# A change to a kernel

A Trainium2 kernel in Tile. Each change is traced through the code before it is run; then its result is given, and at the end why.

## The inputs

From the reference program:

~~~python
D_MODEL = 1024
BATCH = 1
SEQ = 1024
DEPTH = 2
GRID_W = 64
CTX_LEN = 256
EPS = 1e-6
D_FF = 4 * D_MODEL
N_MOD = 6
NA_HEADS = 8
NA_HEAD_DIM = D_MODEL // 16
NA_WIDTH = NA_HEADS * NA_HEAD_DIM
NA_KH = 8
NA_KW = 16
LRU_WIDTH = D_MODEL // 2
LRU_HEADS = 8
LRU_BLOCK = LRU_WIDTH // LRU_HEADS
LRU_CONV = 4
LRU_C = 8.0
GLA_HEADS = 4
GLA_DK = D_MODEL // 16
GLA_DV = D_MODEL // 8
GLA_KEY = GLA_HEADS * GLA_DK
GLA_VAL = GLA_HEADS * GLA_DV
GLA_RANK = 16
GLA_TAU = 16.0
GLA_CHUNK = 64
GQA_HEADS = 8
GQA_KV_HEADS = 2
GQA_HEAD_DIM = D_MODEL // 16
GQA_Q = GQA_HEADS * GQA_HEAD_DIM
GQA_KV = GQA_KV_HEADS * GQA_HEAD_DIM
Q_BLOCK = 128
ROPE_THETA = 10000.0
EVEN_IN = 3 * NA_WIDTH + 2 * LRU_WIDTH
EVEN_SPLITS = (NA_WIDTH, 2 * NA_WIDTH, 3 * NA_WIDTH, 3 * NA_WIDTH + LRU_WIDTH)
ODD_IN = 2 * GLA_KEY + 2 * GLA_VAL + 2 * GLA_RANK + GQA_Q + 2 * GQA_KV
kernel_name = 'hybrid_natten_rglru_gla_gqa_prefix'
F32 = jnp.float32
~~~

The reference program's inputs, by name, type and shape:

~~~text
x: float32 [1, 1024, 1024]
c: float32 [1, 1024]
ctx: float32 [1, 256, 1024]
c_ctx: float32 [1024]
norm1_w: float32 [2, 1024]
norm2_w: float32 [2, 1024]
w_mod: float32 [2, 1024, 6144]
b_mod: float32 [2, 6144]
w_ff1: float32 [2, 1024, 4096]
w_ff2: float32 [2, 4096, 1024]
w_in_even: float32 [1, 1024, 2560]
na_rpb: float32 [1, 8, 15, 31]
lru_conv_w: float32 [1, 4, 512]
lru_conv_b: float32 [1, 512]
lru_wa: float32 [1, 2, 8, 64, 64]
lru_ba: float32 [1, 2, 512]
lru_wx: float32 [1, 2, 8, 64, 64]
lru_bx: float32 [1, 2, 512]
lru_lambda: float32 [1, 2, 512]
w_out_even: float32 [1, 1024, 1024]
w_in_odd: float32 [1, 1024, 2336]
gla_wa2: float32 [1, 2, 16, 256]
gla_ba: float32 [1, 2, 256]
gla_norm_w: float32 [1, 128]
gqa_q_norm_w: float32 [1, 64]
gqa_k_norm_w: float32 [1, 64]
w_out_odd: float32 [1, 1024, 1024]
final_norm_w: float32 [1024]
~~~

## The kernel

This version passes the check below. Parts that the changes do not touch are left out, as marked.

~~~python
from contextlib import ExitStack
from itertools import chain
import numpy as np
import concourse.bass as bass
import concourse.tile as tile
from concourse import mybir
from concourse._compat import with_exitstack
F32 = mybir.dt.float32
F32R = mybir.dt.float32r
I32 = mybir.dt.int32
AF = mybir.ActivationFunctionType
OP = mybir.AluOpType
# ... lines 13 to 20 left out
CH = [(0, 512), (512, 512), (1024, 256)]
R_N1, R_N2, R_FN, R_CW, R_CB, R_BA, R_BX, R_LAM, R_GB, R_GN, R_QN, R_KN, R_END = (
    0, 16, 32, 40, 56, 60, 68, 76, 84, 88, 89, 90, 91)
class Emit:
    def __init__(self, ctx, tc, A, out, dbg):
# ... lines 26 to 29 left out
        self.sp = e(tc.tile_pool(name="slots", bufs=45))
# ... lines 31 to 34 left out
        self.dp = e(tc.tile_pool(name="scratch", bufs=1, space=DRAM))
# ... lines 36 to 38 left out
        self.bg = []
# ... lines 40 to 60 left out
        st = self.fp.tile([128] + list(shape), F32, name=self.nm("wst"), tag="ws")
# ... lines 62 to 64 left out
        st, shape = self.wstate[i]
# ... lines 66 to 68 left out
        self.nc.gpsimd.tensor_tensor(lo, st, hi.bitcast(F32), op=OP.subtract)
        self.wstate[i] = (hi, lo)
    def w_ahead(self, n_split, n_dma):
        end = len(self.wplan)
        while self.wsp < min(end, self.wpos + n_split):
# ... lines 74 to 76 left out
        self.w_load(min(self.wsp + n_dma, self.wpos + n_split + n_dma))
# ... lines 78 to 81 left out
    def w_take(self, key, n_split=1, n_dma=2):
        assert self.wplan[self.wpos][0] == key, (key, self.wplan[self.wpos][0])
        i = self.wpos
        self.w_ahead(1, 0)
        self.wpos += 1
        self.w_ahead(n_split, n_dma)
        return self.wstate.pop(i)
# ... lines 89 to 93 left out
    def split(self, hi, lo, src, scale=None):
        if scale is None:
            self.nc.scalar.copy(hi, src)
            self.nc.vector.tensor_tensor(lo, src, hi.bitcast(F32), op=OP.subtract)
        else:
            self.nc.scalar.activation(hi, src, AF.Copy, scale=scale)
            self.nc.vector.scalar_tensor_tensor(lo, src, scale, hi.bitcast(F32),
                                                op0=OP.mult, op1=OP.subtract)
class Act:
    def __init__(self, E, nk, ctx=True):
        self.E, self.t, self.nk = E, {}, nk
# ... lines 105 to 113 left out
    def both(self, k, c, lo=0, n=None):
        n = n or CH[c][1]
        return self.part(k, c, 0)[:, lo:lo + n], self.part(k, c, 1)[:, lo:lo + n]
class Res:
    def __init__(self, E, nk, ctx=True):
        self.lat = [E.S([128, 1024], name="hl") for _ in range(nk)]
        self.ctx = [E.S([128, 4, 256], name="hc") for _ in range((nk + 3) // 4)] if ctx else None
# ... lines 121 to 124 left out
    E.ident = E.C([128, 128], name="ident")
# ... lines 126 to 129 left out
    E.cs = E.C([128, 8, 32], name="cs")
    nc.gpsimd.memset(E.cs, 0.0)
    E.eps = E.C([128, 1], name="eps")
# ... lines 133 to 135 left out
    E.ones = E.C([128, 128], F32R, name="ones")
# ... lines 137 to 141 left out
    E.mod = [E.C([128, 6, 8, 2], name=f"mod{l}") for l in range(2)]
    E.gain = {}
# ... lines 144 to 163 left out
    E.par = E.C([128, R_END], name="par")
    E.bm = E.C([128, 96], name="bm")
# ... lines 166 to 173 left out
class Mods:
    def __init__(self, E, passes, ahead):
        self.E, self.plan, self.ahead = E, [p + (k,) for p in passes for k in range(KT)], ahead
        self.got, self.n = [], 0
    def load(self, n):
        wm = self.E.A["w_mod"]
        while self.n < min(n, len(self.plan)):
# ... lines 181 to 188 left out
            self.got.append(w)
            self.n += 1
    def run(self):
        E, nc = self.E, self.E.nc
        for i, (kind, l, j, k) in enumerate(self.plan):
# ... lines 194 to 214 left out
            for f in range(2):
                src = pt[:, f * 128:f * 128 + 128].rearrange("p (g w) -> p g w", w=32)[:, :, 0:2]
                if kind == "b":
                    dst = m[:, j].rearrange("p (g f) v -> p g f v", f=2)[:, :, f]
                    b = bm[:, j].rearrange("p (g f) -> p g f", f=2)[:, :, f:f + 1]
                    nc.vector.tensor_tensor(dst, src, b.to_broadcast([128, 4, 2]), op=OP.add)
                else:
                    for i in range(2):
                        dst = m[:, i, 4 * j:4 * j + 4].rearrange("p (g f) v -> p g f v", f=2)[:, :, f]
                        b = bm[:, i, 4 * j:4 * j + 4].rearrange("p (g f) -> p g f", f=2)[:, :, f:f + 1]
                        nc.vector.tensor_tensor(dst, src[:, 2 * i:2 * i + 2], b.to_broadcast([128, 2, 2]), op=OP.add)
# ... lines 226 to 233 left out
        E.gain[l, which] = E.C([128, 8, 2], name="gain")
# ... lines 235 to 238 left out
def mod_part(E, src, r, u, k, c, gain, shift):
    nc = E.nc
    v = 0 if c < 2 else 1
    f = E.T([128, CH[c][1]])
    hi, lo = u.part(k, c, 0), u.part(k, c, 1)
    nc.vector.scalar_tensor_tensor(f, src, gain[:, k, v:v + 1], r, op0=OP.mult, op1=OP.mult)
# ... lines 245 to 249 left out
def start(E):
    nc = E.nc
    E.h_d = E.dp.tile([8, 128, 1280], F32, name="h_d")
    xs = [E.S([128, 1024], name="x") for _ in range(10)]
    for i in range(10):
        src = E.A["x"][0, i * 128:i * 128 + 128] if i < 8 else E.A["ctx"][0, i * 128 - 1024:i * 128 - 896]
        nc.sync.dma_start(xs[i], src)
# ... lines 257 to 266 left out
    for c, (t0, n) in enumerate(CH):
# ... lines 268 to 282 left out
    for c, (t0, n) in enumerate(CH):
# ... lines 284 to 291 left out
    for half in range(2):
        for _ in range(9):
            next(mods)
        if half == 0:
            E.w_ahead(2, 0)
        drain(pipe([mod_part(E, raw.part(k, c), rb[0][:, c * 512:c * 512 + 512] if c < 2 else rb[1], u, k, c,
                             E.gain[0, 0], E.mod[0][:, 0])
                    for c in range(3) for k in range(4 * half, 4 * half + 4)], 1))
# ... lines 300 to 304 left out
def proj_fm(E, w, u, cs, done):
    for c in cs:
        n = CH[c][1]
        ps = E.P()
        for k in range(KT):
            E.mm3(ps[:, :n], (w[0][:, k, :], w[1][:, k, :]), u.both(k, c), k == 0, k == KT - 1)
            if k % 2 and k < KT - 1:
                yield
        g = done(c, n, ps)
        if g is not None:
            E.bg.append(g)
        yield
def col_units(key, ap, c0, n):
    return [((key, i), ap[:, c0 + i * 128:c0 + i * 128 + 128].rearrange("(k p) o -> p k o", p=128), [8, 128])
            for i in range(n)]
def run(g):
    while True:
        try:
            next(g)
# ... lines 324 to 330 stand in the diff
def pipe(gens, gap):
    live, n, todo = [], 0, list(gens)
    while live or todo:
        if todo and n % gap == 0:
            live.append(todo.pop(0))
        live = [g for g in live if next(g, "end") != "end"]
        n += 1
        yield
def drain(g):
    for _ in g:
        pass
def lru_setup(E):
    nc = E.nc
    lam = E.par[:, R_LAM:R_LAM + 8]
    y, z, q, s = (E.Y([128, 8]) for _ in range(4))
    nc.vector.tensor_scalar(y, lam, -1.0, None, op0=OP.mult)
    nc.vector.tensor_tensor(y, y, lam, op=OP.max)
# ... lines 348 to 359 left out
    E.n8 = E.C([128, 8], name="n8")
    E.p4 = E.C([128, 8], name="p4")
    nc.vector.tensor_scalar(E.n8, s, -8.0, None, op0=OP.mult)
    nc.vector.tensor_scalar(E.p4, s, 4.0, None, op0=OP.mult)
    E.gw = []
    for half in range(2):
        f = E.S([128, 2, 2, 2, 128], name="gwf")
        nc.gpsimd.memset(f, 0.0)
        for jj in range(2):
            for d in range(2):
                for g, nm in enumerate(("lru_wa", "lru_wx")):
                    for hh in range(2):
                        h = (half * 2 + jj) * 2 + hh
                        nc.sync.dma_start(f[hh * 64:hh * 64 + 64, jj, d, g, hh * 64:hh * 64 + 64],
                                          E.A[nm][0, d, h])
        E.gw.append(f)
def lru_tile(E, j, xl, gl, ct, o_d):
# ... lines 377 to 392 left out
    R, I, A, CD = ([E.S(sh, name="lru") for _ in range(2)] for sh in ([128, 1024],) * 3 + ([128, 4, 256],))
    for d in range(2):
        dst = [[R[d][:, 0:512], R[d][:, 512:1024], CD[d][:, 0]], [I[d][:, 0:512], I[d][:, 512:1024], CD[d][:, 2]]]
        for g in (1, 0):
            b = E.par[:, (R_BA, R_BX)[g] + d * 4 + j:(R_BA, R_BX)[g] + d * 4 + j + 1]
            for c in range(3):
                n = CH[c][1]
                ps = E.P()
                nc.tensor.matmul(ps[:, :n], gw[:, d, g, :], xp[c], start=True, stop=True)
                nc.scalar.activation(dst[g][c], ps[:, :n], AF.Sigmoid, bias=b)
# ... lines 403 to 422 left out
        yield
        f = slice(None, None, -1) if d else slice(None)
        last = cd[:, 3, 0:1] if d else cd[:, 3, 255:256]
        v.tensor_tensor_scan(cd[:, 3, f], cd[:, 1, f], cd[:, 2, f], 0.0, op0=OP.mult, op1=OP.add)
        v.tensor_tensor_scan(r[:, f], a[:, f], i[:, f], last, op0=OP.mult, op1=OP.add)
        yield
    yield
    yield
    ys = ((R[0], R[1], gl), (CD[0][:, 3], CD[1][:, 3], ct[:, 1]))
    for y, y1, g in ys:
        nc.gpsimd.tensor_tensor(y, y, y1, op=OP.add)
    yield
    for y, y1, g in ys:
        nc.gpsimd.tensor_tensor(y, y, g, op=OP.mult)
    yield
    for c in range(3):
        n = CH[c][1]
# ... lines 440 to 446 stand in the diff
    d = E.dp.tile([128, 135], F32, name="rpb_d")
    z = E.T([128, 135])
    nc.vector.memset(z, 0.0)
    nc.sync.dma_start(d, z)
    for h in range(8):
        nc.sync.dma_start(bass.AP(tensor=d.tensor, offset=d.offset + h * 17 * 127 + 127 + 48,
                                  ap=[[127, 15], [1, 31]]), E.A["na_rpb"][0, h])
    E.rpb_d = d
    E.m1 = E.C([128, 64], name="m1")
    nc.sync.dma_start(E.m1, E.A["k_na_mask"])
    E.m2 = E.S([128, 640], name="m2")
    nc.sync.dma_start(E.m2, E.A["k_na_mask2"])
def na_head_load(E, h, qk_d, v_d):
    nc = E.nc
    j, o = h // 2, (h % 2) * 64
    hd = {}
    for i in range(2):
        q = E.S([128, 1024], F32R, name="qst")
        for z in range(2):
            nc.sync.dma_start(q.bitcast(F32)[z * 64:z * 64 + 64], qk_d[0][j][i, o:o + 64, 0:1024])
# ... lines 467 to 470 left out
    for i in range(2):
        nc.sync.dma_start(k.bitcast(F32)[i * 64:i * 64 + 64], qk_d[1][j][i, o:o + 64, 0:1024])
        nc.sync.dma_start(x.bitcast(F32)[i * 64:i * 64 + 64, 2], qk_d[1][j][i, o:o + 64, 1024:1280])
        for z in range(2):
            nc.sync.dma_start(x.bitcast(F32)[z * 64:z * 64 + 64, i], qk_d[0][j][i, o:o + 64, 1024:1280])
    nc.sync.dma_start(v.bitcast(F32), v_d[h // 4, 0:8, :, h % 4 * 128:h % 4 * 128 + 128].rearrange("t p v -> p t v"))
    nc.sync.dma_start(x.bitcast(F32)[:, 3].rearrange("p (t v) -> p t v", t=2),
                      v_d[h // 4, 8:10, :, h % 4 * 128:h % 4 * 128 + 128].rearrange("t p v -> p t v"))
# ... lines 479 to 499 left out
class AttnUnit:
    def __init__(self, E, qs, pieces, vtiles, soft, groups, o_ps, fin=None):
        self.E, self.qs, self.pieces, self.vtiles, self.soft = E, qs, pieces, vtiles, soft
# ... lines 503 to 505 left out
    def scores(self):
        E, nc = self.E, self.E.nc
        pss = []
        for piece in self.pieces:
# ... lines 510 to 516 left out
            pss.append(ps)
        self.ss = [E.S([128, n], name="sc") if n > 512 else E.T([128, n], name="sc") for n in self.groups]
        self.st = E.Y([128, 8], name="st")
        self.nm = self.soft(pss, self.ss, self.st)
# ... lines 521 to 524 left out
        nc, st = self.E.nc, self.st
# ... lines 526 to 528 left out
        for s, n in zip(self.ss, self.groups):
            nc.gpsimd.tensor_tensor(s, s, st[:, 7:8].to_broadcast([128, n]), op=OP.mult)
        self.cols = [s[:, o:o + 128] for s, n in zip(self.ss, self.groups) for o in range(0, n, 128)]
        self.pts = []
    def turn(self, b):
        E, nc = self.E, self.E.nc
        m = min(4, self.nt - 4 * b)
        ps = E.P()
        for t in range(m):
            nc.tensor.transpose(ps[:, t * 128:t * 128 + 128], self.cols[4 * b + t], E.ident)
        pt = E.S([128, m, 2, 128], F32R, name="pt")
        src = ps[:, :m * 128].rearrange("p (t q) -> p t q", q=128)
        nc.scalar.copy(pt[:, :, 0], src)
        nc.vector.tensor_tensor(pt[:, :, 1], src, pt.bitcast(F32)[:, :, 0], op=OP.subtract)
        self.pts.append(pt)
    def values(self):
        o_ps = self.o_ps()
# ... lines 546 to 552 stand in the diff
    while True:
        live = [next(units, None)] + live[:-1]
        if not any(live) and not later:
            return
        u, a, b, c = live[0], live[1], live[lag], live[lag + 1]
        if u:
            u.scores()
        if a:
            a.norm()
        if u:
            u.nm = u.nm()
        if later:
            later.pop(0)()
        if live[-1] and live[-1].fin:
            later += [lambda: None, live[-1].fin()]
        if b:
            for i in range(b.nb):
                b.turn(i)
        if u:
# ... lines 572 to 577 stand in the diff
    nc = E.nc
    a = slice(64 * parity, 64 * parity + 64)
    b = slice(64 - 64 * parity, 128 - 64 * parity)
    t = E.T([128, 512])
    nc.scalar.copy(t[a], ps[b])
    nc.vector.tensor_tensor(t[a], ps[a], t[a], op=OP.add)
    v = t[a].rearrange("p (u s q) -> p u s q", u=2, s=2)
    if not flip:
        nc.gpsimd.tensor_tensor(dst.rearrange("p (u q) -> p u q", u=2), v[:, :, 0], v[:, :, 1], op=OP.add)
        return
    for i in range(2):
        w = v[:, i].rearrange("p s (r q) -> p s r q", q=64)
        d = dst[:, i * 128:i * 128 + 128].rearrange("p (r q) -> p r q", q=64)[:, :, ::-1]
        nc.gpsimd.tensor_tensor(d, w[:, 0], w[:, 1], op=OP.add)
class Pair:
    def __init__(self, E):
        self.E, self.ps = E, None
# ... lines 595 to 634 left out
def na_attention(E, qk_d, v_d, O, head, fill=None):
    heads = {0: head}
# ... lines 637 to 639 left out
    def head_units(h):
        j, par = h // 2, h % 2
        if par == 0:
            ol[j] = (E.S([128, 1024], name="ol"), E.T([128, 256], name="oc"))
        hd = heads.pop(h)
        def fin(pair, m):
            def f():
                rows = slice(par * 64, par * 64 + 64)
                if m < 8:
                    attn_out(E, pair.ps, par, ol[j][0][rows, (m - 1) * 128:(m + 1) * 128], True)
                else:
                    attn_out(E, pair.ps, par, ol[j][1][rows, :])
                return lambda: rest(m)
            return f
        def rest(m):
            if par == 1 and m in (3, 7, 9):
                c = (3, 7, 9).index(m)
                src = ol[j][0][:, c * 512:c * 512 + 512] if c < 2 else ol[j][1]
                E.split(O.part(j, c, 0), O.part(j, c, 1), src)
        for m in range(8):
            if m == 2 and h + 1 < 8:
                heads[h + 1] = na_head_load(E, h + 1, qk_d, v_d)
            if m >= 4 and h + 1 < 8:
                na_head_mask(E, heads[h + 1], m - 4)
            if m % 2 == 0:
                pair = Pair(E)
            yield na_unit(E, h, m, hd, pair.part(m % 2), fin(pair, m) if m % 2 else None)
# ... lines 667 to 673 stand in the diff
        if nm == "v":
            for i in range(2):
                E.w_plan([((nm, j, i), wi[i * 512:(i + 1) * 512, c0:c0 + 256].rearrange("(k p) o -> p k o", p=128),
                           [4, 256])])
        else:
            E.w_plan([((nm, j), wi[:, c0:c0 + 128].rearrange("(k p) o -> p k o", p=128), [8, 128])])
    for c in (0, 2, 1):
        E.w_plan(col_units(("wo", c), E.A["w_out_even"][0], 0, 8))
M0_ORDER = ([(nm, c0 + j * 128, j) for j in range(4) for nm, c0 in (("x", 1536), ("g", 2048))]
            + [("v", 1024, 0), ("v", 1280, 1)]
            + [(nm, c0 + j * 128, j) for j in range(4) for nm, c0 in (("q", 0), ("k", 512))])
def mixer0(E, u, st):
    nc = E.nc
    o_d = [E.dp.tile([4, 128, 2, n], F32, name=E.nm("o_d")) for _, n in CH]
    qk_d = [[E.dp.tile([2, 128, 1280], F32, name=E.nm("qk_d")) for _ in range(4)] for _ in range(2)]
    v_d = E.dp.tile([2, 10, 128, 512], F32, name="v_d")
    xg = {}
    E.lrus = []
    def step_lru(n=1):
        for _ in range(n):
            while E.lrus and next(E.lrus[0], "end") == "end":
                E.lrus.pop(0)
    def sink(nm, j):
        if nm == "x":
            xg[j] = [E.S([128, 1024], name="xl"), None, E.S([128, 4, 256], name="ct")]
        elif nm == "g":
            xg[j][1] = E.S([128, 1024], name="gl")
        def done(c, n, ps):
            if nm in "xg":
                i = "xg".index(nm)
                dst = xg[j][i][:, c * 512:c * 512 + 512] if c < 2 else xg[j][2][:, i]
                if nm == "x":
                    nc.scalar.copy(dst, ps[:, :n])
                else:
                    nc.scalar.activation(dst, ps[:, :n], AF.Gelu_apprx_tanh)
            else:
                t = E.S([128, 2, n], F32R, name="qks")
                hi, lo, src = t[:, 0], t[:, 1], ps[:, :n]
                if nm == "q" and c < 2:
# ... lines 713 to 720 stand in the diff
    for half in range(2):
        for c in range(3):
            n = CH[c][1]
            for k in range(4 * half, 4 * half + 4):
                for i in range(2):
                    if k == 0:
                        acc[i, c] = E.P()
                    E.mm3(acc[i, c][:, :n], (first[i][0][:, k], first[i][1][:, k]), u.both(k, c), k == 0, k == KT - 1)
        next(st, None)
    for i, (nm, _, j) in enumerate(M0_ORDER[:2]):
        done = sink(nm, j)
        for c in range(3):
            done(c, CH[c][1], acc.pop((i, c)))
    del first
    next(st, None)
    lru_setup(E)
# ... lines 737 to 743 stand in the diff
            for k in range(KT):
                E.mm3(ps[:, :256], u.both(k, c, o, 128), (wv[k // 4][0][:, k % 4], wv[k // 4][1][:, k % 4]),
                      k == 0, k == KT - 1)
                if k == 3:
# ... lines 748 to 764 stand in the diff
    na_attention(E, qk_d, v_d, O, head, fill)
    drain(fill)
    for k in range(4, 8):
        for c in range(2):
            nc.sync.dma_start(O.tile(k, c).bitcast(F32), o_d[c][k - 4])
    for kk in range(2, 4):
        nc.sync.dma_start(O.tile(2 * kk, 2).bitcast(F32),
                          o_d[2][2 * kk - 4:2 * kk - 2].rearrange("k p i t -> p k i t"))
    return O
def load_res(E, ctx=True):
    h = Res(E, 8, ctx)
    nc = E.nc
    for k in range(8):
        nc.sync.dma_start(h.lat[k], E.h_d[k, :, 0:1024])
    if ctx:
        for i in range(2):
            nc.sync.dma_start(h.ctx[i], E.h_d[i * 4:i * 4 + 4, :, 1024:1280].rearrange("k p t -> p k t"))
    return h
def twice(g):
    while next(g, "end") != "end":
        next(g, None)
        yield
def step(g, n=1):
    for _ in range(n):
        if g is not None:
            next(g, None)
def out_proj(E, l, O, h, c, fill=None):
# ... lines 792 to 794 left out
    for n in range(8):
        w = E.w_take((("wo", c), n), 2, 2)
# ... lines 797 to 799 left out
        for _ in proj_fm(E, w, O, [c], done):
            step(fill)
def rms_bcast(E, tiles, n, ones, inv, lag=3):
# ... lines 803 to 814 left out
    for _ in range(lag):
# ... lines 816 to 825 left out
def norm_mod(E, h, u, c, gain, shift):
    n = CH[c][1]
    r = yield from rms_bcast(E, [h.part(k, c) for k in range(KT)], n, E.ones, 1.0 / D)
    yield from pipe([mod_part(E, h.part(k, c), r, u, k, c, gain, shift) for k in range(KT)], 1)
def ff_ops(cs, G=2, lead=False):
    ops = []
    n = 32 // G
    for g in range(n):
        for c in cs:
            ops.append((1, g, c))
            prev = (g, cs[cs.index(c) - 1]) if c != cs[0] else (g - 1, cs[-1])
            if prev[0] >= 0:
                ops.append((2,) + prev)
    ops.append((2, n - 1, cs[-1]))
# ... lines 840 to 850 left out
def ff_plan(E, l, ops, G=2):
    w1, w2 = E.A["w_ff1"][l], E.A["w_ff2"][l]
    seen = set()
    for kind, g, _ in ops:
        if (kind, g) in seen:
            continue
        seen.add((kind, g))
        for i in range(g * G, g * G + G):
            if kind == 1:
                ap, shape = w1[:, i * 128:(i + 1) * 128].rearrange("(k p) o -> p k o", p=128), [8, 128]
            else:
                ap, shape = w2[i * 128:(i + 1) * 128, :], [1024]
            E.w_plan([((f"w{kind}", l, i), ap, shape)])
def ff(E, l, u, h, ops, G=2, fill=None, after=None):
    nc = E.nc
    gate = E.mod[l][:, 5]
    hid, W = {}, {}
    fills = [fill] if fill is not None else []
# ... lines 869 to 874 stand in the diff
                fills.pop(0)
    def ff1(g, c):
        n = CH[c][1]
        for i in range(G):
            w = W[1, g][i]
            ps = E.P()
            for k in range(KT):
                E.mm3(ps[:, :n], (w[0][:, k], w[1][:, k]), u.both(k, c), k == 0, k == KT - 1)
            r = E.T([128, n])
            nc.scalar.activation(r, ps[:, :n], AF.Relu)
            nc.gpsimd.tensor_tensor(r, r, r, op=OP.mult)
# ... lines 886 to 892 stand in the diff
        for o in range(8):
            ps = E.P()
            for i in range(G):
                w, t = W[2, g][i], hid[g, c, i]
                E.mm3(ps[:, :n], (w[0][:, o * 128:o * 128 + 128], w[1][:, o * 128:o * 128 + 128]),
                      (t[:, 0], t[:, 1]), i == 0, i == G - 1)
# ... lines 899 to 905 stand in the diff
    def need(i):
        if i < len(ops) and ops[i][:2] not in W:
            kind, g, _ = ops[i]
            E.w_ahead(G, 0)
            W[kind, g] = [E.w_take((f"w{kind}", l, g * G + j), 0, 0) for j in range(G)]
            E.w_load(E.wpos + 2)
    need(0)
    for i, (kind, g, c) in enumerate(ops):
        need(i + 1)
        if i + 1 == len(ops):
            E.w_ahead(2, 2)
        (ff1, ff2)[kind - 1](g, c)
        if last[kind, g] == i:
            del W[kind, g]
# ... lines 920 to 925 stand in the diff
    nc = E.nc
    b = E.T([128, 128])
    nc.vector.memset(b, 0.0)
    for h in range(2):
        nc.vector.memset(b[h * 64:h * 64 + 64, h * 64:h * 64 + 64], 1.0)
    E.blk = E.C([128, 128], F32R, name="blk")
    nc.vector.tensor_copy(E.blk, b)
def head_norm(E, ps, n, w, c, cosin, put):
    nc = E.nc
    f = E.S([128, n], name="hf")
    nc.scalar.copy(f, ps[:, :n])
    r = yield from rms_bcast(E, [f], n, E.blk, 1.0 / 64, 6)
    nc.vector.scalar_tensor_tensor(f, f, w, r, op0=OP.mult, op1=OP.mult)
    if cosin is not None:
        cos, sin = (t[:, c * 512:c * 512 + 512] for t in cosin)
        g = E.S([128, n], name="hg")
        nc.vector.stream_shuffle(g, f, [(i + 16) % 32 for i in range(32)])
# ... lines 943 to 949 left out
def gqa_unit(E, q, kl, kc, vl, vc, m, o_ps, fin):
# ... lines 951 to 953 left out
    def soft(pss, ss, st):
        for i in range(3):
            n = 512 if i < 2 else 256
            dst = ss[0][:, i * 512:i * 512 + 512] if i < 2 else ss[1]
            nc.vector.tensor_scalar(dst, pss[i][:, :n], 1.0, None, op0=OP.mult, op1=OP.max,
# ... lines 959 to 966 left out
def gqa_load(E, q_d, h):
    j, o = h // 2, (h % 2) * 64
    q = []
    for i in range(2):
# ... lines 971 to 973 left out
        q.append(t)
    return q
def gqa_attention(E, q_d, q0, kl, kc, vl, vc, O, fill=None):
    heads = {0: q0}
    ol = {}
    def units():
        for h in range(8):
            j, par, g = h // 2, h % 2, h // 4
            if par == 0:
                ol[j] = E.S([128, 1024], name="ol")
            q = heads.pop(h)
            for m in range(8):
                if m == 2 and h + 1 < 8:
                    heads[h + 1] = gqa_load(E, q_d, h + 1)
                if m % 2 == 0:
                    pair = Pair(E)
                yield gqa_unit(E, q, kl[g], kc[g], vl[g], vc[g], m, pair.part(m % 2),
                               fin(pair, m, j, par) if m % 2 else None)
    def fin(pair, m, j, par):
        def f():
            attn_out(E, pair.ps, par, ol[j][par * 64:par * 64 + 64, (m - 1) * 128:(m + 1) * 128])
            return lambda: rest(m, j, par)
        return f
    def rest(m, j, par):
# ... lines 998 to 1004 stand in the diff
    gl, el = E.S([128, 1024], name="gl"), E.S([128, 1024], name="el")
    if d == 0:
        R["cx"] = E.S([128, 4, 256], name="cx")
    gc, ec = R["cx"][:, 2 * d], R["cx"][:, 2 * d + 1]
    part = lambda t, tc, c: t[:, c * 512:c * 512 + 512] if c < 2 else tc
    for c in range(3):
        n = CH[c][1]
        ps = E.P()
        nc.tensor.matmul(ps[:, :n], R["wa2"][:, d, j * 128:j * 128 + 128], part(R["lr"], R["lrc"], c),
                         start=True, stop=True)
        nc.scalar.activation(part(el, ec, c), ps[:, :n], AF.Abs, bias=b)
        nc.vector.tensor_scalar(part(gl, gc, c), ps[:, :n], b, 0.0, op0=OP.add, op1=OP.min)
        yield
    for t in (el, ec):
        nc.scalar.activation(t, t, AF.Exp, scale=-1.0)
    yield
    for t in (el, ec):
        nc.scalar.activation(t, t, AF.Ln, bias=1.0)
    yield
    nc.vector.tensor_tensor(gl, gl, el, op=OP.subtract)
    nc.vector.tensor_tensor(gc, gc, ec, op=OP.subtract)
# ... lines 1026 to 1028 left out
    for src, dst, o, nch in ((gl, el, 0, 8), (gc, ec, 8, 2)):
        for i in range(nch):
            s = slice(i * 128, i * 128 + 128)
            nc.vector.tensor_tensor_scan(dst[:, s][:, rev], R["ones"], src[:, s][:, rev], 0.0,
                                         op0=OP.mult, op1=OP.add)
        v = dst.rearrange("p (c t) -> p c t", t=128)
        nc.vector.tensor_copy(dec[:, 0, o:o + nch], v[:, :, mid])
        nc.vector.tensor_copy(dec[:, 1, o:o + nch], v[:, :, last])
        yield
    nc.vector.tensor_tensor(dec[:, 2], dec[:, 1], dec[:, 0], op=OP.subtract)
    for dst, o, nch in ((el, 0, 8), (ec, 8, 2)):
        v = dst.rearrange("p (c t) -> p c t", t=128)
        nc.vector.tensor_tensor(v, v, dec[:, 0, o:o + nch, None].to_broadcast([128, nch, 128]), op=OP.subtract)
    nc.scalar.activation(dec, dec, AF.Exp, scale=1.0 / 16)
    nc.scalar.activation(gl, el, AF.Exp, scale=1.0 / 16)
    nc.scalar.activation(el, el, AF.Exp, scale=-1.0 / 16)
    nc.scalar.activation(ec, ec, AF.Exp, scale=-1.0 / 16)
    yield
# ... lines 1047 to 1058 stand in the diff
    def batch(chs):
        m = len(chs)
        ps = E.P()
        for i, ch in enumerate(chs):
            src = el[:, ch * 128:ch * 128 + 128] if ch < 8 else ec[:, (ch - 8) * 128:(ch - 8) * 128 + 128]
            nc.tensor.transpose(ps[:, i * 128:i * 128 + 128], src, E.ident)
        yield
        kt = E.T([128, 512])
        nc.scalar.copy(kt[:, :m * 128], ps[:, :m * 128])
        yield
        pu = E.P()
        for i, ch in enumerate(chs):
            for h in range(2):
                nc.tensor.matmul(pu[64 * h:64 * h + 64, i * 128:i * 128 + 128],
                                 kt[:, i * 128 + 64 * h:i * 128 + 64 * h + 64],
                                 v[ch][:, (2 * j + h) * 128:(2 * j + h) * 128 + 128], start=True, stop=True)
        yield
        t = E.T([128, 512])
        for i, ch in enumerate(chs):
            nc.vector.tensor_scalar(t[:, i * 128:i * 128 + 128], pu[:, i * 128:i * 128 + 128],
                                    dec[:, 2, ch:ch + 1], None, op0=OP.mult)
        for i, ch in enumerate(chs):
            n = order.index(ch) + 1
# ... lines 1082 to 1084 left out
            dst = ss[:, order[n]] if order[n] < 8 else t[:, i * 128:i * 128 + 128]
            if st[0] is not None:
                nc.vector.scalar_tensor_tensor(dst, st[0], dec[:, 1, ch:ch + 1], new, op0=OP.mult, op1=OP.add)
            st[0] = dst
# ... lines 1089 to 1093 left out
    yield
def gla_out(E, c, head, R):
    nc = E.nc
    h = head % 2
    v, att = R["v"], R["att"]
    pss = []
    for d in range(2):
        ps = E.P()
        for i in range(4):
            ch = c * 4 + i
            nc.tensor.matmul(ps[:, i * 128:i * 128 + 128], R["kin", d][:, ch * 128:ch * 128 + 128],
                             R["qz", d][h][:, ch * 128:ch * 128 + 128], start=True, stop=True)
        pss.append(ps)
    yield
    both = E.S([128, 2, 512], name="gf")
    sg, f = both[:, 0], both[:, 1]
    nc.sync.dma_start(sg, R["sg_d"][head, :, c * 512:c * 512 + 512])
    for d in range(2):
        nc.vector.copy_predicated(att[:, d], R["tri"][:, d, None, :].to_broadcast([128, 4, 128]).bitcast(I32),
                                  pss[d].rearrange("p (i t) -> p i t", t=128))
    po = E.P()
    for i in range(4):
        ch = c * 4 + i
        o = po[:, i * 128:i * 128 + 128]
# ... lines 1118 to 1125 stand in the diff
    nc.scalar.copy(f, po)
    r = yield from rms_bcast(E, [f], 512, E.ones, 1.0 / 128, 5)
    nc.vector.scalar_tensor_tensor(f, f, E.par[:, R_GN:R_GN + 1], r, op0=OP.mult, op1=OP.mult)
    nc.gpsimd.tensor_tensor(f, f, sg, op=OP.mult)
    yield
# ... lines 1131 to 1137 stand in the diff
def mixer1_plan(E):
    wi = E.A["w_in_odd"][0]
    def unit(key, c0, n=128):
        E.w_plan([(key, wi[:, c0:c0 + n].rearrange("(k p) o -> p k o", p=128), [8, n])])
    def values(j):
        for i in range(2):
            c0 = O_GV + j * 256
            E.w_plan([(("gv", j, i), wi[i * 512:i * 512 + 512, c0:c0 + 256].rearrange("(k p) o -> p k o", p=128),
                       [4, 256])])
    at = {"k": O_K, "v": O_V, "q": O_Q, "gk": O_GK, "gq": O_GQ, "gg": O_GG}
    for nm, j in M1_ORDER:
        if nm == "gv":
            values(j)
        elif nm != "lr":
            unit((nm, j), at[nm] + j * 128)
    for c in range(2):
        E.w_plan(col_units(("wo", c), E.A["w_out_odd"][0], 0, 8))
def mixer1(E, u, norms):
    nc = E.nc
    gqa_setup(E)
    cosin = [E.S([128, 1024], name="rope") for _ in range(2)]
    for i in range(2):
        nc.sync.dma_start(cosin[i], E.A["k_rope"][:, i])
    q_d = [E.dp.tile([2, 128, 1024], F32, name=E.nm("q_d")) for _ in range(4)]
    k_d = E.dp.tile([2, 128, 1280], F32, name="k_d")
    sg_d = E.dp.tile([4, 128, 1024], F32, name="sg_d")
    o_d = E.dp.tile([2, 4, 128, 2, 512], F32, name="go_d")
    wq, wk = E.par[:, R_QN:R_QN + 1], E.par[:, R_KN:R_KN + 1]
    def spill(dst, c, n, scale=None):
# ... lines 1167 to 1173 stand in the diff
    v_d = E.dp.tile([2, 128, 10, 128], F32, name="gv_d")
    def v_done(c, n, ps):
        f = E.S([128, n], name="vf")
        nc.scalar.copy(f, ps[:, :n])
        yield
        yield
        pt = E.P()
        for i in range(n // 128):
            nc.tensor.transpose(pt[:, i * 128:i * 128 + 128], f[:, i * 128:i * 128 + 128], E.ident)
        yield
        src = pt[:, :n].rearrange("p (t g v) -> p t g v", g=2, v=64)
# ... lines 1185 to 1191 stand in the diff
    def drive(main, side=None, per=1):
        for _ in main:
            tick(E)
            step(side, per)
    def g_done(j):
# ... lines 1197 to 1203 stand in the diff
            nc.scalar.copy(dst[:, c * 512:c * 512 + 512] if c < 2 else cdst, ps[:, :n])
        return f
    def norm_steps():
        while norms:
            if next(norms[0], "end") == "end":
                norms.pop(0)
            yield
    R = {"sg_d": sg_d, "o_d": o_d, "kg": {}, "qg": {}, "kgc": {}, "v": {}}
    mx = E.S([128, 4, 256], name="glac")
    vt = []
    wlr = E.S([128, 8, 32], name="wlr")
    nc.sync.dma_start(wlr, E.A["w_in_odd"][0, :, O_LR:O_LR + 32].rearrange("(k p) o -> p k o", p=128))
    wt = E.S([128, 1024], name="glaw")
    R["lr"], R["lrc"] = E.S([128, 1024], name="lr"), mx[:, 0]
    R["wa2"] = wt[:, 0:512].rearrange("p (d o) -> p d o", d=2)
    R["tri"] = wt[:, 512:768].rearrange("p (d t) -> p d t", d=2)
    R["ones"] = wt[:, 768:896]
# ... lines 1221 to 1227 left out
    ws = [E.w_take(key, 2 - i, 0) for i, key in enumerate(M1_ORDER[:3])]
    E.w_load(E.wpos + 2)
    side = norm_steps()
    for c in (0, 2, 1):
        for i in range(3):
            if i == 0 or c < 2:
                drive(proj_fm(E, ws[i], u, [c], dones[i]), side, 2)
        while len(norms) > (0, 0, 1)[c]:
            step(side)
    del ws
    def low_rank():
        for c in range(3):
            n = CH[c][1]
            ps = E.P()
            for k in range(KT):
                g = k % 4
                for i in range(2):
                    nc.tensor.matmul(ps[32 * g:32 * g + 32, :n], wlr[:, k], u.part(k, c, i).bitcast(F32),
                                     start=k < 4 and i == 0, stop=k >= 4 and i == 1)
            nc.scalar.copy(R["lr"][:, c * 512:c * 512 + 512] if c < 2 else R["lrc"], ps[:, :n])
            yield
    def values(j):
# ... lines 1250 to 1256 stand in the diff
            for k in range(KT):
                E.mm3(ps[:, :256], u.both(k, c, o, 128), (wv[k // 4][0][:, k % 4], wv[k // 4][1][:, k % 4]),
                      k == 0, k == KT - 1)
                if k == 3:
                    yield
            nc.scalar.copy(R["v"][t][:, j * 256:j * 256 + 256], ps[:, :256])
            yield
    def unit(nm, j):
        if nm == "gv":
            return values(j)
        if nm == "lr":
            return low_rank()
        w = E.w_take((nm, j))
        if nm == "gk":
            R["kg"][j], R["kgc"][j] = E.S([128, 1024], name="kg"), mx[:, 1 + j]
            return proj_fm(E, w, u, (2, 0, 1), ev(R["kg"][j], R["kgc"][j]))
        if nm == "gq":
            R["qg"][j] = E.S([128, 1024], name="qg")
            return proj_fm(E, w, u, range(2), ev(R["qg"][j]))
        if nm == "k":
            return proj_fm(E, w, u, range(3), k_done)
        return proj_fm(E, w, u, range(2), (q_done if nm == "q" else g_done)(j))
# ... lines 1279 to 1285 stand in the diff
        for j in range(2):
            while j and not ready:
                yield
            yield from pipe([gla_dir(E, d, j, R) for d in range(2)], 2)
            if j == 0:
                R["att"] = E.S([128, 2, 4, 128], name="att")
                nc.gpsimd.memset(R["att"], 0.0)
            yield from pipe([gla_out(E, c, 2 * j + h, R) for h in range(2) for c in range(2)], 3)
    side = gla()
    for nm, j in M1_ORDER[cut:]:
        drive(unit(nm, j), side)
        if nm == "gq":
            ready.add(1)
    E.mark('gqa')
    O = Act(E, 8)
    kl, vl = [], []
    kc = E.S([128, 4, 256], F32R, name="kc")
    for g in range(2):
        kl.append(E.S([128, 1024], F32R, name="kl"))
        vl.append(E.S([128, 8, 128], F32R, name="vl"))
        nc.sync.dma_start(vl[g].bitcast(F32), v_d[g, :, 0:8])
        nc.sync.dma_start(kc.bitcast(F32)[:, 2 + g], v_d[g, :, 8:10].rearrange("p t v -> p (t v)"))
        for i in range(2):
# ... lines 1309 to 1314 stand in the diff
    drain(fill)
    for c in range(2):
        for k in range(4):
            nc.sync.dma_start(O.tile(k, c).bitcast(F32), o_d[c, k])
    return O
def final(E, h, c, fw):
    nc = E.nc
    for i in range(4):
        t0 = c * 512 + i * 128
        st = E.Y([128, 8], name="fst")
        pss = []
        for b in range(2):
            ps = E.P()
            for k in range(4):
                nc.tensor.transpose(ps[:, k * 128:k * 128 + 128],
                                    h.lat[b * 4 + k][:, t0:t0 + 128], E.ident)
            q = E.T([128, 512])
            nc.scalar.activation(q, ps, AF.Square, accum_out=st[:, b:b + 1])
            pss.append(ps)
# ... lines 1334 to 1344 left out
def kernel_body(ctx: ExitStack, tc: tile.TileContext, A, out, dbg=None, upto=99):
    E = Emit(ctx, tc, A, out, dbg)
# ... lines 1347 to 1355 left out
    st = start(E)
    u = next(st)
# ... lines 1358 to 1360 left out
    if upto == 1:
        for k in range(8):
            for c in range(3):
                t = E.T([128, CH[c][1]])
                nc.vector.tensor_tensor(t, O.part(k, c, 0).bitcast(F32), O.part(k, c, 1).bitcast(F32), op=OP.add)
                nc.sync.dma_start(dbg["dbg"][k, :, CH[c][0]:CH[c][0] + CH[c][1]], t)
# ... lines 1367 to 1387 left out
    fills = ff(E, 0, u, h0, ops0, fill=norm[1], after=norm1)
# ... lines 1389 to 1393 left out
    if upto == 5:
        for k in range(8):
            for c in range(2):
                t = E.T([128, CH[c][1]])
                nc.vector.tensor_tensor(t, O.part(k, c, 0).bitcast(F32), O.part(k, c, 1).bitcast(F32), op=OP.add)
                nc.sync.dma_start(dbg["dbg"][k, :, CH[c][0]:CH[c][0] + CH[c][1]], t)
# ... lines 1400 to 1415 left out
    fills = ff(E, 1, u, h, ops1, fill=norm[1], after=lambda c: final(E, h, c, fw))
# ... lines 1417 to 1421 left out
    st = np.clip(qc - 8, 0, 48)
# ... lines 1423 to 1444 left out
def kernel(**inputs):
# ... lines 1446 to 1449 left out
    for name, a in [(n, inputs[n]) for n in _INS] + list(constants().items()):
        a = np.ascontiguousarray(a)
        arrays[f"in_{name}"] = a
        A[name] = nc.dram_tensor(f"in_{name}", a.shape, mybir.dt.from_np(a.dtype), kind="ExternalInput").ap()
# ... lines 1454 to 1458 left out
~~~

## The check

Each version is built for the chip and then run in the instruction-level simulator with its race detector on. The run must end, and the outputs must be finite and agree with the reference within bounds. A version can fail by a data race, a semaphore race, a deadlock, NaN or inf, wrong values, a read of memory that it has not written, or a refusal by the build. The simulator fills memory that was never written with NaN and refuses most reads of bytes that still belong to an earlier tile. Tile gives a tile its slot at its first write; tiles of one tag take their slots in the order in which the code first writes them, while other ready work may be reordered; a deadlock over slots is found when the kernel is built. The race detector takes semaphore waits and drains, with what follows from them, as order. Queue order serves between TensorE's matmuls and transposes, except in the row-tile case below; on another engine it does not order a compute instruction's write after an earlier compute instruction's read, whatever the distance. It also counts as data races, when nothing orders them, two engines on one PSUM bank and 32-partition quadrant, reads included; two matmuls from different row tiles of one tiling mode into one bank and quadrant; and two Pool instructions in which different Q7 cores both read or both write the same 16 partitions, the cores being counted from each operand's start partition. A wait on an engine's compute instruction covers its earlier compute instructions. Most reads of SBUF or PSUM bytes last written under another tensor's name are refused, padding included.

## Change 1, to the kernel above

~~~diff
--- before.py
+++ after.py
@@ -324,7 +324,15 @@
         except StopIteration as e:
             return e.value
 def tick(E):
-    E.bg = [g for g in E.bg if next(g, "end") != "end"]
+    now, E.bg = E.bg, []
+    now = [g for g in now if next(g, "end") != "end"]
+    E.bg = now + E.bg
+def store(E, dst, src, lag=4):
+    def g():
+        for _ in range(lag):
+            yield
+        E.nc.sync.dma_start(dst, src)
+    E.bg.append(g())
 def flush(E):
     while E.bg:
         tick(E)
@@ -440,7 +448,7 @@
         src = R[0][:, c * 512:c * 512 + 512] if c < 2 else CD[0][:, 3]
         o = E.S([128, 2, n], F32R, name="yo")
         E.split(o[:, 0], o[:, 1], src)
-        nc.sync.dma_start(o_d[c][j], o.bitcast(F32))
+        store(E, o_d[c][j], o.bitcast(F32))
         yield
 def na_bias_setup(E):
     nc = E.nc
@@ -546,7 +554,7 @@
         for t in range(self.nt):
             self.E.nc.tensor.matmul(o_ps, self.vtiles[t], self.pts[t // 4][:, t % 4].rearrange("p a q -> p (a q)"),
                                     start=t == 0, stop=t == self.nt - 1, skip_group_check=True)
-def run_attention(units, fill=None, lag=3):
+def run_attention(E, units, fill=None, lag=3):
     live = [None] * (lag + 3)
     later = []
     units = iter(units)
@@ -572,6 +580,7 @@
             u.exp()
         if c:
             c.values()
+        tick(E)
         if fill is not None:
             next(fill, None)
 def attn_out(E, ps, parity, dst, flip=False):
@@ -667,7 +676,7 @@
         pair = Pair(E)
         for m in range(2):
             yield na_ctx_unit(E, m, hd, pair.part(m), fin(pair, 9) if m else None)
-    run_attention((g for h in range(8) for g in head_units(h)), fill)
+    run_attention(E, (g for h in range(8) for g in head_units(h)), fill)
 def mixer0_plan(E):
     wi = E.A["w_in_even"][0]
     for nm, c0, j in M0_ORDER:
@@ -713,8 +722,8 @@
                     hi, lo = (a.rearrange("p (r q) -> p r q", q=64)[:, :, ::-1] for a in (hi, lo))
                     src = src.rearrange("p (r q) -> p r q", q=64)
                 E.split(hi, lo, src, 0.125 if nm == "q" else None)
-                nc.sync.dma_start(qk_d["qk".index(nm)][j][:, :, CH[c][0]:CH[c][0] + n].rearrange("i p t -> p i t"),
-                                  t.bitcast(F32))
+                store(E, qk_d["qk".index(nm)][j][:, :, CH[c][0]:CH[c][0] + n].rearrange("i p t -> p i t"),
+                      t.bitcast(F32))
         return done
     first = [E.w_take(M0_ORDER[i][::2], 1 - i, 2) for i in range(2)]
     acc = {}
@@ -737,7 +746,7 @@
     na_bias_setup(E)
     E.lrus.append(lru_tile(E, 0, *xg.pop(0), o_d))
     def values(half):
-        wv = [E.w_take(("v", half, i), n_split=1 - i) for i in range(2)]
+        wv = [E.w_take(("v", half, i)) for i in range(2)]
         for t in range(10):
             c, o = (t // 4, (t % 4) * 128) if t < 8 else (2, (t - 8) * 128)
             ps = E.P()
@@ -748,17 +757,19 @@
                     yield
             st = E.T([128, 4, 2, 64], F32R, name="vs")
             E.split(st[:, :, 0], st[:, :, 1], ps[:, :256].rearrange("p (h v) -> p h v", v=64))
-            nc.sync.dma_start(v_d[half, t], st.bitcast(F32).rearrange("p h i v -> p (h i v)"))
+            store(E, v_d[half, t], st.bitcast(F32).rearrange("p h i v -> p (h i v)"))
             yield
     for nm, c0, j in M0_ORDER[2:]:
         for i, _ in enumerate(values(j) if nm == "v" else proj_fm(E, E.w_take((nm, j), 2, 2), u, range(3), sink(nm, j))):
+            tick(E)
             step_lru(i % 2)
         if nm == "g":
             E.lrus.append(lru_tile(E, j, *xg.pop(j), o_d))
-        if (nm, j) == ("k", 2):
+        if (nm, j) == ("q", 3):
             head = na_head_load(E, 0, qk_d, v_d)
     while E.lrus:
         step_lru()
+        tick(E)
     E.mark('na')
     O = Act(E, 8)
     fill = Mods(E, [("b", 0, j) for j in (2, 3, 4, 5)] + [("b", 1, 0), ("b", 1, 1)], 3).run()
@@ -869,6 +880,7 @@
     left = {}
     for o in ops:
         left[o[2]] = left.get(o[2], 0) + (o[0] == 2)
+    pace = 2
     def tick(n):
         for _ in range(n):
             while fills and next(fills[0], "end") == "end":
@@ -886,7 +898,7 @@
             t = (E.S if c < 2 else E.T)([128, 2, n], F32R, name="hid")
             E.split(t[:, 0], t[:, 1], r)
             hid[g, c, i] = t
-            tick(5 if c < 2 else 2)
+            tick(2 * pace + 1 if c < 2 else pace)
     def ff2(g, c):
         n = CH[c][1]
         v = 0 if c < 2 else 1
@@ -899,7 +911,7 @@
             nc.vector.scalar_tensor_tensor(h.part(o, c), ps[:, :n], gate[:, o, v:v + 1], h.part(o, c),
                                            op0=OP.mult, op1=OP.add)
             if o % 2:
-                tick(3 if c < 2 else 1)
+                tick(pace + 1 if c < 2 else 1)
         for i in range(G):
             del hid[g, c, i]
     last = {o[:2]: i for i, o in enumerate(ops)}
@@ -920,6 +932,7 @@
         left[c] -= kind == 2
         if kind == 2 and left[c] == 0 and after is not None:
             fills.append(after(c))
+            pace = 1
     return fills
 O_GQ, O_GK, O_GV, O_GG, O_LR, O_Q, O_K, O_V = 0, 256, 512, 1024, 1536, 1568, 2080, 2208
 def gqa_setup(E):
@@ -998,7 +1011,7 @@
         if par == 1 and m % 4 == 3:
             c = m // 4
             E.split(O.part(4 + j, c, 0), O.part(4 + j, c, 1), ol[j][:, c * 512:c * 512 + 512])
-    run_attention(units(), fill)
+    run_attention(E, units(), fill)
 def gla_dir(E, d, j, R):
     nc = E.nc
     b = E.par[:, R_GB + d * 2 + j:R_GB + d * 2 + j + 1]
@@ -1047,12 +1060,14 @@
     qz = [E.S([128, 1024], name="qz") for _ in range(2)]
     for h in range(2):
         o, z = slice(64 * h, 64 * h + 64), slice(64 - 64 * h, 128 - 64 * h)
+        if h == 0:
+            nc.gpsimd.tensor_tensor(ec, ec, R["kgc"][j], op=OP.mult)
+            nc.gpsimd.tensor_tensor(el, el, R["kg"][j], op=OP.mult)
         nc.gpsimd.memset(qz[h][z], 0.0)
         nc.vector.scalar_tensor_tensor(qz[h][o], R["qg"][j][o], 0.125, gl[o], op0=OP.mult, op1=OP.mult)
-    nc.gpsimd.tensor_tensor(ec, ec, R["kgc"][j], op=OP.mult)
-    nc.gpsimd.tensor_tensor(el, el, R["kg"][j], op=OP.mult)
     R["qz", d], R["kin", d] = qz, el
-    yield
+    for _ in range(3):
+        yield
     ss = E.S([128, 8, 128], name="ss")
     st = [None]
     v = R["v"]
@@ -1118,8 +1133,11 @@
         for d in range(2):
             nc.tensor.matmul(o, R["ss", d][:, ch], R["qz", d][h][:, ch * 128:ch * 128 + 128],
                              start=d == 0, stop=False)
-        if i == 1:
-            yield
+    yield
+    yield
+    for i in range(4):
+        ch = c * 4 + i
+        o = po[:, i * 128:i * 128 + 128]
         for d in range(2):
             nc.tensor.matmul(o, v[ch][:, head * 128:head * 128 + 128], att[:, d, i], start=False, stop=d == 1)
     yield
@@ -1131,7 +1149,7 @@
     yield
     t = E.S([128, 2, 512], F32R, name="go")
     E.split(t[:, 0], t[:, 1], f)
-    nc.sync.dma_start(R["o_d"][c, head], t.bitcast(F32))
+    store(E, R["o_d"][c, head], t.bitcast(F32))
     yield
 M1_ORDER = [("v", 0), ("gg", 0), ("gg", 1), ("k", 0), ("lr", 0), ("q", 0), ("gk", 0), ("q", 1), ("gq", 0), ("q", 2),
             ("gv", 0), ("q", 3), ("gv", 1), ("gk", 1), ("gq", 1), ("gg", 2), ("gg", 3)]
@@ -1167,7 +1185,7 @@
         def put(f):
             t = E.S([128, 2, n], F32R, name="qkst")
             E.split(t[:, 0], t[:, 1], f, scale)
-            nc.sync.dma_start(dst[:, :, CH[c][0]:CH[c][0] + n].rearrange("i p t -> p i t"), t.bitcast(F32))
+            store(E, dst[:, :, CH[c][0]:CH[c][0] + n].rearrange("i p t -> p i t"), t.bitcast(F32))
         return put
     def k_done(c, n, ps):
         return head_norm(E, ps, n, wk, c, cosin if c < 2 else None, spill(k_d, c, n))
@@ -1185,7 +1203,7 @@
         vs = E.S([128, 2, n // 128, 128], F32R, name="vs")
         for g in range(2):
             E.split(vs[:, g, :, 0:64], vs[:, g, :, 64:128], src[:, :, g])
-            nc.sync.dma_start(v_d[g, :, c * 4:c * 4 + n // 128], vs[:, g].bitcast(F32))
+            store(E, v_d[g, :, c * 4:c * 4 + n // 128], vs[:, g].bitcast(F32))
         yield
     def q_done(j):
         return lambda c, n, ps: head_norm(E, ps, n, wq, c, cosin, spill(q_d[j], c, n, 0.125))
@@ -1197,7 +1215,7 @@
         def f(c, n, ps):
             t = E.T([128, n])
             nc.scalar.activation(t, ps[:, :n], AF.Silu)
-            nc.sync.dma_start(sg_d[j, :, c * 512:c * 512 + 512], t)
+            store(E, sg_d[j, :, c * 512:c * 512 + 512], t)
         return f
     def ev(dst, cdst=None):
         def f(c, n, ps):
@@ -1250,7 +1268,7 @@
         if j == 0:
             vt.extend(E.S([128, 2, 512], name="vtok") for _ in range(5))
             R["v"].update({t: vt[t // 2][:, t % 2] for t in range(10)})
-        wv = [E.w_take(("gv", j, i), n_split=1 - i) for i in range(2)]
+        wv = [E.w_take(("gv", j, i)) for i in range(2)]
         for t in (8, 9, 0, 1, 2, 3, 4, 5, 6, 7):
             c, o = (t // 4, (t % 4) * 128) if t < 8 else (2, (t - 8) * 128)
             ps = E.P()
@@ -1279,7 +1297,6 @@
     cut = M1_ORDER.index(("gv", 1))
     for nm, j in M1_ORDER[3:cut]:
         drive(unit(nm, j))
-    flush(E)
     E.mark('gla')
     ready = set()
     def gla():
@@ -1309,6 +1326,9 @@
             nc.sync.dma_start(kl[g].bitcast(F32)[i * 64:i * 64 + 64], k_d[i, g * 64:g * 64 + 64, 0:1024])
             nc.sync.dma_start(kc.bitcast(F32)[i * 64:i * 64 + 64, g], k_d[i, g * 64:g * 64 + 64, 1024:1280])
     q0 = gqa_load(E, q_d, 0)
+    for _ in range(8):
+        step(side)
+        tick(E)
     fill = chain(twice(side), Mods(E, [("b", 1, j) for j in (2, 3, 4, 5)], 2).run())
     gqa_attention(E, q_d, q0, kl, [kc[:, g] for g in range(2)], vl,
                   [kc[:, 2 + g].rearrange("p (t v) -> p t v", t=2) for g in range(2)], O, fill)
~~~

### Trace

1. Hunks in the diff's order.
- `tick`/`store`: background list `E.bg`; a DMA is emitted some ticks later.
- `lru_tile`: `yo` slot, DRAM `o_d`.
- `run_attention`: takes `E`, ticks once per pass.
- mixer0 `done`: `qks` slot, DRAM `qk_d`.
- mixer0 `values`: default `w_take`; `v_d` store deferred, T tile `vs`.
- mixer0 loop: ticks; head 0 load moved from ("k", 2) to ("q", 3).
- `ff`: variable `pace`.
- gqa: `run_attention` call.
- `gla_dir`: order of the `ec`/`el` products and `qz`; three yields.
- `gla_out`: the four PSUM groups in `po` are split into two loops; `o_d` store deferred.
- mixer1: deferred `k_d`/`q_d`, `v_d` and `sg_d` stores; default `w_take` for `gv`; `flush(E)` removed; eight extra steps and ticks before attention.

2. `tick`. The old form rebuilt the list while running, so an append made inside a generator would be stepped in the same tick. Now `now, E.bg = E.bg, []` and `E.bg = now + E.bg` keep it for the next tick, which matters for `v_done` and for the put of `head_norm`, which call `store`. `store` yields four times and emits its DMA on the fifth `next`. `dst` and `src` are arguments of a fresh call, so later loop values do not replace them. Closed.

3. Is every mixer0 DRAM read emitted after its deferred write? Order after the first two units: x/g, v 0, v 1, q0, k0, q1, k1, q2, k2, q3, k3. `na_head_load(E, 0, ...)` runs after q3 and reads q0, k0 and `v_d[0]`. The stores of `v_d[0]` were appended during v 0, and the last of them are emitted early in v 1. Head 6 reads q3 and k3 at `m == 2` of head 5, dozens of `tick(E)` calls into attention. `o_d` is read after `na_attention`, while its stores were appended before `E.mark('na')`. Closed by `tick(E)` in `run_attention`.

4. Weights in `values`. At i = 1 the split lookahead rises from 0 to 1. Held then: 2 taken, 1 split, 2 loading, five in all. Other units use `w_take((nm, j), 2, 2)`: 1 taken, 2 split, 2 loading, also five. The pool line is left out, but the count is no higher than one already used. For `gv` the count is five too, no higher than in mixer0, though mixer1's units taken with the plain `w_take((nm, j))` hold four.

5. Slots. A deferred store needs only its own tile, already written, and waits for no new slot, so it adds no cycle over the 45 slots. The depth of the T pool is left out, but the same reasoning applies. The head 0 load now takes its slots later.

6. `ff`. `pace = 2` is set in the body of `ff`, read by closures `ff1` and `ff2`, and changed to 1 in that same body, so no unbound local arises. At 2 the calls are `tick(5)`/`tick(2)` and `tick(3)`/`tick(1)`, as before. Both `run_attention` callers printed pass `E`.

7. `gla_dir`. At h = 0, `ec` and `el` are multiplied before `qz` is written. `qz` reads `gl` and `qg`, neither of which is changed by those products. The batches' transposes of `el`/`ec` still come after. Values are unchanged.

8. Removed `flush`, and the mixer1 reads. `v_d` and `k_d` come from units 0 and 3, and their loads are emitted after all units. Tightest is `sg_d[3]`: gg 3 gives 8 trips, the last store is appended before trip 8's tick and is emitted on the fifth tick, the fourth of the eight new ones. Head 3's `gla_out` needs `ready`, set before gg 2's first trip, then all of `gla_dir` for j = 1. The yields printed for `gla_dir` are 3 chunks, Exp, Ln, 2 in the scan loop, one after the exponentials and 3 new ones, 11 before any batch; batches add more, and two heads-worth of `gla_out` stand in front of head 3. Before attention there are 16 + 8 = 24 side steps, and the gg 3 store comes at the 20th. Reaching head 3 takes the 11, then several batches with at least three yields each, then head 2's two units at gap 3. With three batches over ten chunks that is past 20. The batch driver lines are left out, so this is likely rather than proved. `o_d` for GLA: attention has over 64 passes with two side steps each, so side ends early and later ticks emit its stores.

9. `att` is shared by pipelined `gla_out` units with gap 3. Unit A writes it in segment 2 and reads it in segment 4 (n = 3, A runs before B in `live`). B writes it at n = 4. Tile sees A's reads first. Closed.

10. `gla_out` accumulation in `po`. `po = E.P()` is used through `po[:, i * 128:i * 128 + 128]` for i = 0..3: 512 fp32 columns, 2 KiB, one bank, all 128 partitions. The first loop emits, per i, `start=d == 0, stop=False`. The second emits `start=False, stop=d == 1`. Does a later start disturb an earlier region? By the Trainium skill's PSUM page, a matmul with `first_mm` clears the written bits (not the data) of the whole 2 KiB bank on the quadrants it writes, and a matmul without it overwrites where the bit is clear.

11. By hand.
- i = 0: d = 0 clears the bank and sets bits for columns 0..127; d = 1 adds.
- i = 1: d = 0 with start clears all bits, columns 0..127 included, then sets 128..255.
- i = 2: start clears again and sets 256..383.
- i = 3: start clears again and sets 384..511; d = 1 adds.
- Second loop, i = 0: `att[:, 0, 0]` with `start=False` meets clear bits in 0..127 and overwrites the sum of the two `R["ss", d]` products; d = 1 then adds to that. The same holds for i = 1 and i = 2. Only i = 3 keeps its state terms.

12. Was it so before? The old loop finished all four matmuls of region i, the last with `stop=d == 1`, before the start of region i + 1. Cleared bits then belonged to a complete sum whose data stayed. The split creates four open groups in one bank, which the skill names as giving wrong numbers and no error. Everything is queued on TensorE in emission order, so every schedule loses those terms.

13. Does the loss reach an output? `nc.scalar.copy(f, po)` reads all 512 columns, `f` is normalised by `rms_bcast`, gated and stored to `R["o_d"]`, then loaded into `O.tile(k, c)` for the output projection. For three chunks out of four, in all heads and both halves, the inter-chunk state is missing in both directions. The values stay finite, since the overwritten data are real products. A group check may exist (`skip_group_check=True` appears elsewhere); its rule is not shown, so it cannot carry the verdict, though a refusal for the open groups is an alternative.

14. Weighing. The deferred DRAM stores hold up, with `sg_d[3]` the nearest. The cleared bits in `po` are certain on every schedule. The forecast is a run that ends with finite but wrong outputs.

Verdict before the run: it gives wrong values (chance of passing: 4 in 100).

### Result

The version deadlocked.

~~~text
DeadlockException: Deadlock detected!
Tile hg2583_15704 (needed by I-15705, InstStreamShuffle from kernel.py::955) is waiting for a slot of tag 's' of pool 'slots' (bufs=45); all of that tag's slots are held by act2302_13957, act2306_13977, act2310_13998, act2314_14019, act2316_14024, act2320_14045, act2322_14050, act2326_14071, act2371_14268, act2375_14284, act2379_14300, act2383_14320, act2401_14411, act2403_14415, act2405_14420, act2407_14425, act2409_14430, act2411_14435, act2413_14440, act2415_14445, cx2571_15620, el2570_15619, el2578_15663, gl2569_15618, gl2577_15662, glac2359_14217, glaw2361_14220, hf2555_15554, hf2559_1558 [cut]
If the tiles on a line above must be live at the same time, raise bufs= for their tag or give some of them another tag.
  line 1475, in kernel: with tile.TileContext(nc) as tc:
~~~

## Trying a fix

The stream shuffle of `head_norm` needs `hg2583`, but all 45 slots of tag `s` are held. The printed part names 20 `act`, `cx`, two `el`, two `gl`, `glac`, `glaw` and two `hf`; then it is cut. Both `hf` are likely the two chunks of ("q", 3). The change removed `flush(E)`, so `gla()` takes `gl`, `el` and `cx` before those norms have their `hg`. Live besides are `kg`, `qg`, `lr`, five `vtok` and two `rope`: 39. Six more would be three weight pairs, likely from these slots. Nothing held can go before `hg` is placed. The repair must end the norms before `gla()` starts. The restored flush does that and frees `rope` too; undoing only the `gv` lookahead would leave almost no room. The second fault, step 12's open groups in `po`, is mended by closing each region's sum after both waits.

~~~diff
--- before.py
+++ after.py
@@ -1128,4 +1128,6 @@
                                   pss[d].rearrange("p (i t) -> p i t", t=128))
     po = E.P()
+    yield
+    yield
     for i in range(4):
         ch = c * 4 + i
@@ -1134,9 +1136,4 @@
             nc.tensor.matmul(o, R["ss", d][:, ch], R["qz", d][h][:, ch * 128:ch * 128 + 128],
                              start=d == 0, stop=False)
-    yield
-    yield
-    for i in range(4):
-        ch = c * 4 + i
-        o = po[:, i * 128:i * 128 + 128]
         for d in range(2):
             nc.tensor.matmul(o, v[ch][:, head * 128:head * 128 + 128], att[:, d, i], start=False, stop=d == 1)
@@ -1298,4 +1295,5 @@
     for nm, j in M1_ORDER[3:cut]:
         drive(unit(nm, j))
+    flush(E)
     E.mark('gla')
     ready = set()
~~~

After the flush no `hf`, `hg`, `rope` or pending `qkst` stands beside the first `gla_dir` pair. Recounted with three weight pairs, the peak at the second `qz` pair is about 44 of 45. Each region of `po` is again started and finished before the next start, and both waits stay in front of the `att` products. The risk is slot pressure from the longer life of `gf`, or another deadlock further on in the left-out parts; a pass is more likely than not. Chance of passing: 72 in 100.

The patched version passed the check.

The pass confirms that the restored flush ends the deadlock and shows the patched `po` order clean. No run tested either hunk alone; the patched version was not run on a chip. The patch cures the fault but gives up the overlap of pending norms with GLA and the early state products. "The repair must end the norms" is too strong: enough `E.bg` ticks before `gla()` for each pending norm to take its "hg" and "qkst" should also do. The slot counts guess at left-out lines.

## Why change 1 failed

By the rule stated under "The check", tiles of one tag are first written in code order. A generator that holds one tile and has yet to take another therefore stands behind whatever is first written in between. `head_norm` takes "hf", waits inside `rms_bcast`, then takes "hg". Before the change, `flush(E)` ended every such generator in `E.bg` before `gla()` was stepped.

On a chip. The build stops while the instructions are being ordered, so no program exists and nothing reaches a chip.

The trace in hindsight. Step 5 is wrong to close the slots: "A deferred store needs only its own tile, already written, and waits for no new slot, so it adds no cycle over the 45 slots." It looked at the stores alone, though a deferred store also holds its slot longer, and it counted no overlap. Step 8 examined the removed `flush(E)` only for late DRAM accesses. It never asked which `E.bg` generators still had `E.S` tiles to take; `g = E.S([128, n], name="hg")` after `yield from rms_bcast(...)` beside `gl, el = E.S(...), E.S(...)` would have shown it. Step 8 also overcounts with "two heads-worth of `gla_out` stand in front of head 3": in the `j == 1` pipe only head 2's two units stand there, as its own later sentence has it.

Steps 10 to 13 describe a separate hazard, the open groups in `po`. The build stopped before any value was computed, so no run shows the loss, and the patched version completes each region before the next start. Step 14 ranked that hazard first, although a build failure comes before any value.

To carry over. When a change removes a flush of background generators, list the pool tiles each pending generator has yet to take, and count them with the tiles already held and those that the next phase opens, against `bufs`.
